# A change to a kernel

A Trainium2 kernel in raw Bass. Each change is traced through the code before it is run; then its result is given, and at the end why.

## The inputs

From the reference program:

~~~python
D_MODEL = 1024
BATCH = 1
SEQ = 256
DEPTH = 2
HEAD_DIM = 64
RET_DIM = D_MODEL // 4
RET_HEADS = RET_DIM // HEAD_DIM
RET_CHUNK = 128
SSD_DIM = D_MODEL // 2
SSD_HEADS = SSD_DIM // HEAD_DIM
SSD_GROUPS = 2
SSD_STATE = 64
SSD_CONV = 4
SSD_CHUNK = 128
SSD_CONV_DIM = SSD_DIM + 2 * SSD_GROUPS * SSD_STATE
SWA_DIM = D_MODEL // 4
SWA_HEADS = SWA_DIM // HEAD_DIM
SWA_KV_HEADS = 2
SWA_KV_DIM = SWA_KV_HEADS * HEAD_DIM
WINDOW = 128
REL_BUCKETS = 32
REL_MAX_DIST = WINDOW
MIX_DIM = RET_DIM + SSD_DIM + SWA_DIM
IN_SIZES = (RET_DIM, RET_DIM, RET_DIM, RET_DIM,
            SSD_DIM, SSD_CONV_DIM, SSD_HEADS,
            SWA_DIM, SWA_KV_DIM, SWA_KV_DIM)
IN_DIM = sum(IN_SIZES)
D_FF = 2816
N_EXPERTS = 8
TOP_K = 2
D_FF_EXPERT = 3584
N_DENSE = (DEPTH + 1) // 2
N_MOE = DEPTH // 2
DEEPNORM_ALPHA = (2 * DEPTH) ** 0.25
DEEPNORM_BETA = (8 * DEPTH) ** -0.25
LN_EPS = 1e-5
CHUNK = 64
N_MEM = 256
MLSTM_HEADS = 4
MLSTM_WIDTH = D_MODEL
QKV_BLOCK = 4
MLSTM_CONV = 4
def setup_inputs(seed=0):
    out = dict(first_inputs(seed))
    for name, value in second_inputs(seed + 1).items():
        if name != "x":
            out[name + "_2"] = value
    return out
def setup_inputs(seed=0):
    import zlib
    import numpy as np
    out = dict(_drawn_inputs(seed))
    spreads = {}
    factors = {'conv_b': 3.517,
     'ssd_norm_w': 2.783,
     'sinks': 7.304,
     'router_b': 4.965,
     'ml_conv_b_2': 3.308,
     'ml_norm_g_2': 6.043,
     'ml_skip_2': 8.0,
     'cv_ln_g_2': 4.883,
     'cv_ln_b_2': 5.718,
     'cv_b_pw_2': 3.518,
     'norm_x_2': 8.0,
     'norm_mem_2': 8.0,
     'norm_ffn_2': 2.706,
     'ffn_b_up_2': 2.691,
     'ffn_dw_b_2': 2.776,
     'final_norm_2': 2.786}
    for name, (base, spread) in spreads.items():
        noise = np.random.default_rng([zlib.crc32(name.encode()), seed]).standard_normal(out[name].shape)
        drawn = base * np.exp(spread * noise) if base else spread * noise
        out[name] = __import__('jax').numpy.asarray(drawn.astype(out[name].dtype))
    for name, factor in factors.items():
        out[name] = (out[name] * factor).astype(out[name].dtype)
    return out
~~~

## The kernel

This version passes the check below. Parts that the changes do not touch are left out, as marked.

~~~python
import math
import numpy as np
import concourse.bass as bass
from concourse import mybir
from contextlib import ExitStack
F32 = mybir.dt.float32
F32R = mybir.dt.float32r
I32 = mybir.dt.int32
ACT = mybir.ActivationFunctionType
ALU = mybir.AluOpType
AX = mybir.AxisListType.X
AP = bass.AP
D = 1024
S = 256
# ... lines 15 to 21 left out
NRAW = 4
NH = 3
USZ = 2048
ARENA = 16680
C_ID, C_INV, C_ONE, C_TRI, C_NEG, C_SW = 0, 128, 160, 288, 416, 672
# ... lines 27 to 41 left out
    half = 32
# ... lines 43 to 148 left out
class Signal:
    def __init__(self, sem, unit=1):
        self.sem, self.unit, self.n, self.total, self.at = sem, unit, 0, 0, {}
    def up(self, *step):
        self.n += self.unit
        self.total = max(self.total, self.n)
        if step:
            assert self.at.setdefault(step, self.n) == self.n, step
        return self.sem, self.unit
    def __call__(self, *step):
        return self.sem, self.at[step] if counted[0] else 1
    def last(self):
        return self.sem, self.n
    def all(self):
        return self.sem, max(self.total, 1)
# ... lines 164 to 169 left out
def view(ap, *dims):
    return AP(ap.tensor, ap.offset, [list(ap.ap[0])] + [list(d) for d in dims])
# ... lines 172 to 174 left out
def emit_program(nc, ctx, A, out):
# ... lines 176 to 182 left out
    HI = sb("HI", [128, NH, USZ], F32R)
# ... lines 184 to 186 left out
    X = sb("X", [128, 2, D])
    CST = sb("CST", [128, C_HOT])
    PC = sb("PC", [128, 12 * 128])
    AR = sb("AR", [128, ARENA])
    MOD = sb("MOD", [128, 2, 48])
    BT = sb("BT", [128, 4, 256])
# ... lines 193 to 196 left out
    PS = ctx.enter_context(nc.psum_tensor("PS", [128, 8, 512], F32))
    ident = CST[:, C_ID:C_ID + 128]
# ... lines 199 to 203 left out
    def ar(off, *shape):
        n = int(np.prod(shape))
        assert off + n <= ARENA, (off, shape)
        a = AR[:, off:off + n]
        if len(shape) == 2:
            a = a.rearrange("p (a b) -> p a b", a=shape[0])
        if len(shape) == 3:
            a = a.rearrange("p (a b c) -> p a b c", a=shape[0], b=shape[1])
        return a
# ... lines 213 to 224 left out
    RS, RSM, SQ, MHALF = sm(2), sm(2), sm(4), sm(1)
    dtb, alog, dsk = sm(2, 8), sm(2, 8), sm(2, 8)
    snk, rbias, mbg = sm(2, 4), sm(8), sm(2, 8)
# ... lines 228 to 230 left out
    SMT = sm(256)
    HSC, HSH = sm(8), sm(8)
    FLAG = sm(1).bitcast(I32)
    cst0, cst, hot, xin, small = sig("cst0", 16), sig("cst", 16), sig("hot", 16), sig("xin", 16), sig("small", 16)
# ... lines 235 to 241 left out
    raw = [sig(f"raw{i}", 16) for i in range(NRAW + 6)]
    ada_in = [sig(f"ada{i}", 16) for i in range(6)]
    hi, lo, used = sig("hi"), sig("lo"), sig("used")
    pe_fm, act_fm, dve_fm, act_ev, pe_tm = sig("pe_fm"), sig("act_fm"), sig("dve_fm"), sig("act_ev"), sig("pe_tm")
    pe_front, act_front, dve_front = sig("pe_front"), sig("act_front"), sig("dve_front")
    pe_ada, dve_ada = sig("pe_ada"), sig("dve_ada")
# ... lines 248 to 251 left out
    pe_two, act_two, dve_two, pool_two = sig("pe_two"), sig("act_two"), sig("dve_two"), sig("pool_two")
# ... lines 253 to 262 left out
    SROW, ONER, POSF = AR[0:1, 256:336], AR[0:1, 384:512], AR[0:1, 768:1024]
    POSI = AR[0:1, 512:768].bitcast(I32)
    pc_at, row_dmas, late_dmas, at_row, late_at = {}, [], [], 0, None
    for names, r, src in rows:
# ... lines 267 to 287 left out
    def pcols(name, n, i=0):
        o = pc_at[name] + i
        return PC[:, o:o + n]
    def modc(l, part, c):
        return MOD[:, l, 8 * part + c:8 * part + c + 1]
    mem_cols, early_cols = nc.dram_tensor("scr_mem", [128, 2048], F32), nc.dram_tensor("scr_keys", [5, 128, 512], F32)
    plan = stream_plan(A, mem_cols[:].rearrange("p (c n) -> p c n", c=8))
    CH = {}
# ... lines 296 to 299 left out
    halved = [i for i in range(len(plan)) if i not in whole]
    nth = {i: n for n, i in enumerate(halved)}
    moe_first, moe_last = CH["moe0g"][0], CH["moe7d"][-1]
    ring, slot_of, before, held = [0, 1], [], [], {}
# ... lines 304 to 306 left out
    for i in range(len(plan)):
# ... lines 308 to 317 left out
        else:
            slot_of.append(ring[0])
            ring.append(ring.pop(0))
        before.append(held.get(slot_of[i]))
        held[slot_of[i]] = i
    def size(i):
        return plan[i][1].shape[1] * plan[i][1].shape[2]
    def raw_at(i):
        if slot_of[i] < NRAW:
            return RAW[:, slot_of[i], 0:size(i)]
        o = EARLY_AT[slot_of[i]] if i in EARLY else 2048 * (slot_of[i] - NRAW)
        return AR[:, o:o + size(i)]
    def hi_of(i):
        return HI[:, nth[i] % NH, 0:size(i)].rearrange("p (c n) -> p c n", c=plan[i][1].shape[1])
    def lo_of(i):
        return LO[:, nth[i] % NH, 0:size(i)].rearrange("p (c n) -> p c n", c=plan[i][1].shape[1])
    cursor = {"hi": 0, "lo": 0}
    def load(s, i):
        if before[i] is not None:
            s.wait_ge(*(used if before[i] in whole else lo)(last_use.get(before[i], before[i])))
        elif slot_of[i] in (2, 3):
# ... lines 339 to 345 stand in the diff
            s.wait_ge(*dve_res("z", 1, 0, 1))
        s.dma_start(raw_at(i).rearrange("p (c n) -> p c n", c=plan[i][1].shape[1]), plan[i][1]).then_inc(
            *raw[slot_of[i]].up(i))
    def split_hi(a):
        n = cursor["hi"]
        cursor["hi"] += 1
        if n < len(halved):
            i = halved[n]
            a.wait_ge(*raw[slot_of[i]](i))
# ... lines 355 to 365 stand in the diff
            cursor["lo"] += 1
        else:
            z.then_inc(*dve_fm.up("half", i))
    def split_lo(v):
        m = cursor["lo"]
        cursor["lo"] += 1
        if m < len(halved):
            i = halved[m]
            n = size(i)
            v.wait_ge(*hi(i))
            v.tensor_tensor(LO[:, m % NH, 0:n], raw_at(i), HI[:, m % NH, 0:n].bitcast(F32), ALU.subtract).then_inc(
                *lo.up(i))
    def mm3(t, o, lh, ll, rh, rl, first, last):
        t.matmul(o, lh, rh, start=first, stop=False)
        t.matmul(o, lh, rl, start=False, stop=False)
        return t.matmul(o, ll, rh, start=False, stop=last)
    def mm_fm(t, i, bank, H, L, nb, kcs):
        w = plan[i][1].shape[2]
        m = min(w, 128)
        c, o = slice(m * nb, m * nb + m), PS[0:m, bank, 256 * nb:256 * nb + 256]
# ... lines 386 to 394 left out
    def mm_down(t, i, LH, LL, banks, first, last, finished=None):
# ... lines 396 to 411 left out
    def mm_down_pair(t, pair, LH, LL, banks, finished, between=None):
# ... lines 413 to 427 left out
    def pe_gemm_fm(t, key, H, L, banks, ready):
        for j, i in enumerate(CH[key]):
            b, nbs = banks[j % len(banks)], max(1, plan[i][1].shape[2] // 128)
            t.wait_ge(*lo(i))
            if j >= len(banks):
                t.wait_ge(*act_ev(key, j - len(banks)))
# ... lines 434 to 442 left out
    def pe_gemm_tm(t, key, H, L, banks, ready, between=None):
# ... lines 444 to 468 left out
    def turn(t, parts):
        for d, s_ in parts:
            n = s_.shape[0]
            z = t.transpose(d, s_, ident[0:n, 0:n])
        return z
    XF = ar(0, 8, 256)
    def pe_to_fm(t, tag, src, banks, half=None, order=(0, 1, 2, 3), ready=None):
        for n, cp in enumerate(order):
            b = banks[cp % len(banks)]
            if n >= len(banks):
                t.wait_ge(*dve_fm(tag, "lo", order[n - len(banks)]))
# ... lines 480 to 487 left out
        for _ in range(n):
            t.matmul(PS[:, bank, 0:256], ident, CST[:, C_ONE:C_ONE + 256], start=True, stop=True)
    def pe_rows_to_fm(t, tag, src, half, free=None, spare=5, amid=None):
        for tt in range(2):
# ... lines 492 to 495 left out
            for cp in range(4):
# ... lines 497 to 502 left out
                z = turn(t, [(PS[:, cp, 256 * ci + 128 * tt:256 * ci + 128 * tt + 128],
                              src[:, tt, 128 * (2 * cp + ci):128 * (2 * cp + ci) + 128]) for ci in range(2)])
                if tt:
                    z.then_inc(*pe_fm.up(tag, cp))
    def fm_bank(banks, cp, ci):
        return PS[:, banks[cp % len(banks)], 256 * ci:256 * ci + 256]
    def act_fm_scaled(a, tag, banks, H, scale, order=(0, 1, 2, 3)):
        for cp in order:
            a.wait_ge(*pe_fm(tag, cp))
            for ci in range(2):
                c = 2 * cp + ci
                z = a.activation(H[:, c, :], fm_bank(banks, cp, ci), ACT.Copy, scale=1.0 if scale(c) is None else scale(c))
            z.then_inc(*act_fm.up(tag, cp))
    def dve_fm_scaled(v, tag, banks, H, L, scale, order=(0, 1, 2, 3)):
        for cp in order:
            v.wait_ge(*act_fm(tag, cp))
            for ci in range(2):
                c = 2 * cp + ci
                h = H[:, c, :].bitcast(F32)
                if scale(c) is None:
                    z = v.tensor_tensor(L[:, c, :], fm_bank(banks, cp, ci), h, ALU.subtract)
# ... lines 524 to 531 stand in the diff
                z = a.activation(cols[:, c, :], fm_bank(banks, cp, ci), func, bias=bias(c), scale=scale(c))
            z.then_inc(*act_fm.up(tag, cp))
    def dve_fm_biased(v, tag, H, L, cols=XF, amid=None):
        for cp in range(4):
            if cp == 2 and amid:
                amid()
            cs = slice(2 * cp, 2 * cp + 2)
            v.wait_ge(*act_fm(tag, cp))
            v.tensor_copy(H[:, cs, :], cols[:, cs, :]).then_inc(*dve_fm.up())
            v.wait_ge(*dve_fm.last())
            v.tensor_tensor(L[:, cs, :], cols[:, cs, :], H[:, cs, :].bitcast(F32), ALU.subtract).then_inc(
                *dve_fm.up(tag, "lo", cp))
    def act_to_fm(a, tag, H, cols):
        for cp in range(4):
            a.wait_ge(*dve_fm(tag, "xf", cp))
            a.activation(H[:, 2 * cp:2 * cp + 2, :], cols[:, 2 * cp:2 * cp + 2, :], ACT.Copy).then_inc(*act_fm.up(tag, cp))
    def dve_lo_fm(v, tag, H, L, cp, cols):
        v.wait_ge(*act_fm(tag, cp))
        v.tensor_tensor(L[:, 2 * cp:2 * cp + 2, :], cols[:, 2 * cp:2 * cp + 2, :],
                        H[:, 2 * cp:2 * cp + 2, :].bitcast(F32), ALU.subtract).then_inc(*dve_fm.up(tag, "lo", cp))
    def pool_rsqrt(g, dst, src, eps, *step):
        g.tensor_scalar(dst, src, eps, None, ALU.add).then_inc(*pool_rs.up())
        g.wait_ge(*pool_rs.last())
        g.tensor_tensor(dst, dst, view(MHALF, [0, dst.shape[1]]), ALU.pow).then_inc(*pool_rs.up(*step))
    def act_softplus(a, sa, sv, tmps, *step, between=None):
# ... lines 557 to 560 left out
        a.activation(tt, tt, ACT.Exp, scale=-1.0).then_inc(*sa.up(*step, "exp"))
# ... lines 562 to 565 left out
    def dve_softplus(v, sa, sv, dst, src, sign, tmps, *step, between=(None, None)):
        x, tt, u, w, z = tmps
        v.tensor_scalar(x, src, sign, None, ALU.mult).then_inc(*sv.up(*step, "signed"))
# ... lines 569 to 591 left out
    ADA, ADA_OF, ADA_SUM = [], {}, ((0, 0, 16), (0, 16, 16), (0, 32, 8), (1, 0, 16), (1, 16, 16), (1, 32, 16), (0, 40, 8))
    STAGE = ([ar(8192 + 2048 * i, 2048) for i in range(4)], [RAW[:, 2, 0:1024], RAW[:, 2, 1024:2048]],
             [ar(8192, 2048), ar(10240, 2048)])
    SUMMED = (ar(2304, 2048), RAW[:, 3, :], RAW[:, 3, 0:1024], ar(12288, 2048), ar(14336, 2048), ar(12288, 2048),
              ar(5120, 1024))
    SAME_SUM = {2: 1, 5: 3}
    def ada_plan():
        last, stage_m = {}, [[], [], []]
        def step(n, stage, parts):
            m, slots = len(ADA), STAGE[stage]
            k = len(stage_m[stage])
            ADA.append((n, parts, (0, 4, 0)[stage] + k % len(slots), slots[k % len(slots)],
                        stage_m[stage][k - len(slots)] if k >= len(slots) else None, last.get((n, parts[0][1]))))
            stage_m[stage].append(m)
            last[n, parts[0][1]] = ADA_OF[n] = m
# ... lines 607 to 618 left out
    ada_plan()
    ADA1 = 32
    def ada_load(s, m):
        n, parts, sl, slot, prev, _ = ADA[m]
# ... lines 623 to 629 stand in the diff
        s.dma_start(slot.rearrange("p (c n) -> p c n", n=cols) if len(parts) > 1 else slot,
                    A["w_ada"][l][128 * k:128 * k + r, o:o + cols].rearrange("(c p) n -> p c n", p=128) if len(parts) > 1
                    else A["w_ada"][l][128 * k:128 * k + r, o:o + cols]).then_inc(*ada_in[sl].up(m))
    def ada_step(v, m):
        n, parts, sl, slot, _, before_ = ADA[m]
        v.wait_ge(*ada_in[sl](m))
        for i, (k, c0, cols) in enumerate(parts):
            o, src = SUMMED[n][:, c0:c0 + cols], slot[:, cols * i:cols * i + cols]
            if k == 0:
                if n in SAME_SUM:
                    v.wait_ge(*pe_ada("sum", SAME_SUM[n]))
                v.wait_ge(*dve_front("c"))
                z = v.tensor_scalar(o, src, pcol("c", 0), None, ALU.mult)
            else:
# ... lines 644 to 649 stand in the diff
            z = t.matmul(PS[:, bank, at + j:at + j + 128], SUMMED[n][:, 128 * j:128 * j + 128], ones, start=True, stop=True)
        z.then_inc(*pe_ada.up("sum", n))
    def dve_ada_sum(v, n, bank, at=0):
        l, q0, r = ADA_SUM[n]
        v.wait_ge(*pe_ada("sum", n))
        z = v.tensor_tensor(MOD[:, l, q0:q0 + r], PS[:, bank, at:at + r], pcols(f"b_ada{l}", r, q0), ALU.add)
        for q in (8, 16, 32, 40):
            if q0 <= q < q0 + r:
                z.then_inc(*dve_ada.up())
                v.wait_ge(*dve_ada.last())
                z = v.tensor_scalar(MOD[:, l, q:q + 8], MOD[:, l, q:q + 8], 1.0, None, ALU.add)
        z.then_inc(*dve_ada.up("mod", n))
# ... lines 662 to 669 left out
            s.dma_start(X[:, k, :], A["x"][0, 128 * k:128 * k + 128, :]).then_inc(*xin.up())
    def sp_tables(s):
        s.dma_start(CST[:, C_TRI:C_HOT], A["cst"][:, C_TRI:C_HOT]).then_inc(*cst.up())
    def pe_front_program(t):
# ... lines 674 to 681 stand in the diff
            z = t.matmul(PS[:, 2, 128 + k:129 + k], POSF[:, 128 * k:128 * k + 128], ONER[:, 0:1], start=True, stop=True)
# ... lines 683 to 700 stand in the diff
    RB = ar(4352, 4, 384)
    scr = nc.dram_tensor("scr_bias", [4, 128, 384], F32)
    def act_front_program(a):
        for n, (tile, dst, src) in enumerate(row_dmas):
            if tile == 0:
                a.dma_start(dst, src).then_inc(*(par0 if n else c_in).up())
        a.dma_start(POSI, A["positions"]).then_inc(*small.up())
        o = 0
        for src, n in ((A["dt_bias"], 16), (A["a_log"], 16), (A["d_skip"], 16), (A["sinks"], 8), (A["router_b"], 8),
                       (A["ml_b_gate_2"], 16)):
            a.dma_start(SROW[:, o:o + n], AP(src.tensor, src.offset, [[n, 1], [1, n]])).then_inc(*small.up())
            o += n
        for tile, dst, src in row_dmas:
            if tile:
                a.dma_start(dst, src).then_inc(*par.up())
        a.wait_ge(*dve_front("ones"))
        a.dma_start(relb[0:32, :], A["rel_bias"]).then_inc(*hot.up())
        a.dma_start(HOT[0:33, :], A["cst"][0:33, C_HOT:C_N]).then_inc(*hot.up())
        a.wait_ge(*pe_front("param", 0))
        a.activation(PC[:, 8:128], PS[:, 0, 8:128], ACT.Copy).then_inc(*act_front.up("param", 0))
        a.wait_ge(*pe_front("small"))
        a.activation(posf, PS[:, 2, 128:130], ACT.Copy)
        a.activation(view(dtb, [1, 80]), PS[:, 2, 0:80], ACT.Copy).then_inc(*act_front.up("small"))
        a.wait_ge(*act_front.last())
        a.activation(alog, alog, ACT.Exp).then_inc(*act_front.up("alog"))
        a.wait_ge(*pe_front("param", 1))
        a.activation(PC[:, 128:late_at], PS[:, 1, 0:late_at - 128], ACT.Copy).then_inc(*act_front.up("param", 1))
# ... lines 728 to 735 stand in the diff
        a.activation(COS, ang, ACT.Sin, scale=0.5).then_inc(*act_front.up("cos"))
    def act_bias_out(a):
        a.wait_ge(*act_front("bias", 3))
        a.dma_start(scr[:].rearrange("h p n -> p h n"), RB).then_inc(*bias_out.up())
    def act_bias_in(a):
        a.wait_ge(*bias_out.all())
# ... lines 742 to 744 left out
    def pool_rotary(g):
        g.wait_ge(*act_front("small"))
        g.wait_ge(*cst0.all())
# ... lines 748 to 756 left out
        c2 = float((np.array([2 * math.pi - c1], np.float32).view(np.uint32) & np.uint32(0xFFFFF000)).view(np.float32)[0])
# ... lines 758 to 763 left out
        g.tensor_scalar(ang, ang, math.pi, -math.pi, ALU.min, ALU.max).then_inc(*pool_mix.up("angle"))
    def dve_front_program(v):
        v.memset(ONER, 1.0)
# ... lines 767 to 781 stand in the diff
        v.wait_ge(*dve_front.last())
        v.tensor_scalar(COS, COS, -2.0, 1.0, ALU.mult, ALU.add).then_inc(*dve_front.up("rotary"))
    def act_late_params(a, n):
        if n == 0:
            a.wait_ge(*dve_fm(("f", 0), "lo", 3))
            a.dma_start(WR[:, :, :], A["router_w"][0].rearrange("(c p) n -> p c n", p=128)).then_inc(*misc.up())
        for dst, src in late_dmas[n::7]:
            a.dma_start(dst, src).then_inc(*par_late.up())
    def pe_late_params(t, g):
        if g == 0:
            t.wait_ge(*par_late.all())
        if g == 2:
            t.wait_ge(*act_front("late", 0))
        turn(t, [(PS[:, 2 + g % 2, 128 * (i - 4 * g):128 * (i - 4 * g) + r], PR2(i)[0:r, :])
                 for i in range(4 * g, min(4 * g + 4, 10)) for r in (min(128, late_n - 128 * i),)]).then_inc(
            *pe_front.up("late", g))
    def act_late_columns(a, parts):
        for g in parts:
            o, n = late_at + 512 * g, min(512, late_n - 512 * g)
            a.wait_ge(*pe_front("late", g))
            a.activation(PC[:, o:o + n], PS[:, 2 + g % 2, 0:n], ACT.Copy).then_inc(*act_front.up("late", g))
    def pe_rows(t, tag, cols, bank=0):
# ... lines 804 to 806 left out
    def act_rows(a, tag, dst, bank=0):
        for h in range(2):
            a.wait_ge(*pe_res("rows", tag, h))
            a.activation(dst[:, 512 * h:512 * h + 512], PS[:, bank + h, :], ACT.Copy).then_inc(*act_res.up("rows", tag, h))
# ... lines 811 to 854 left out
    def dve_combine(v, l, j):
        nl, sc, sh = ((0, 32, 24), (1, 8, 0), (1, 32, 24))[2 * l + j]
        v.tensor_tensor(HSC, pcols(f"ln_g{l}{j}", 8), MOD[:, nl, sc:sc + 8], ALU.mult)
        v.tensor_tensor(HSH, pcols(f"ln_b{l}{j}", 8), MOD[:, nl, sc:sc + 8], ALU.mult).then_inc(*dve_res.up())
        v.wait_ge(*dve_res.last())
        v.tensor_tensor(HSH, HSH, MOD[:, nl, sh:sh + 8], ALU.add).then_inc(*dve_res.up("combined", l, j))
# ... lines 861 to 879 left out
    def halves(a):
        return a.rearrange("p (t h) -> p t h", t=2)
    def pe_mixer1(t, l):
        if l == 0:
            t.wait_ge(*xin.all())
            t.wait_ge(*act_front("bias", 3))
# ... lines 886 to 1060 left out
        t.wait_ge(*dve_ada("mod", 4 if l else 1))
# ... lines 1062 to 1079 left out
        if l == 1:
# ... lines 1081 to 1083 left out
            t.wait_ge(*dve_ada("mod", 5))
# ... lines 1085 to 1092 left out
    FIRST_BANKS = [4, 5, 0, 1]
    MIX_BANKS = (2, 3, 0, 1)
    LGB = (6, 3, 7, 2)
    def act_mixer1(a, l):
# ... lines 1097 to 1108 left out
        def ev_xs(c):
            a.wait_ge(*pe_mix("xs", l, c))
            if l and c == 0:
                a.wait_ge(*mem_out.all())
# ... lines 1113 to 1118 left out
            a.wait_ge(*dve_mix("e8", l, 4 * g + 3))
            a.activation(E8[:, 4 * g:4 * g + 4, :], E8[:, 4 * g:4 * g + 4, :], ACT.Exp).then_inc(*act_mix.up("e8", l, g))
        def first_x():
            a.wait_ge(*pool_mix("pad", l))
# ... lines 1123 to 1129 stand in the diff
        if l == 1:
            split_hi(a)
        else:
            act_bias_out(a)
# ... lines 1134 to 1173 left out
        for cp in range(2):
# ... lines 1175 to 1198 left out
        def squares(k):
            a.wait_ge(*dve_mix("gated", l, k))
            for g in range(2):
                z = a.activation(SQR[:, k, 256 * g:256 * g + 256], XS[:, k, 256 * g:256 * g + 256], ACT.Square,
                                 scale=1.0 / 16, accum_out=m4[:, 2 * k + g:2 * k + g + 1])
# ... lines 1204 to 1439 left out
    def pe_ffn(t, key, tag, free_g, free_u, done, before_end, paired=False):
        n = 0
        for p in range(N_PAIRS + 1):
            if p < N_PAIRS:
                for half, nm in ((0, "g"), (1, "u")):
                    i, b = CH[key + nm][p], (p % 2) * 2 + half
                    first = key == "ffn" and p + half == 0
# ... lines 1447 to 1503 left out
        for cp in range(4):
# ... lines 1505 to 1510 left out
        for cp in range(4):
# ... lines 1512 to 1666 left out
    def pe_router(t):
        t.wait_ge(*act_two("memory", "router"))
        i, cols = CH["ek"][0], raw_cols(CH["mf"][0])
# ... lines 1670 to 1721 left out
        for cp in range(2):
# ... lines 1723 to 1782 left out
        v.tensor_tensor(GG, GG, view(den2, [1, 2], [0, 8]), ALU.mult).then_inc(*dve_moe.up("gates"))
# ... lines 1784 to 1863 left out
        a.activation(LB1, LB1, ACT.Copy, scale=ALPHA).then_inc(*act_moe.up("bias"))
# ... lines 1865 to 1976 left out
        for half in range(2):
# ... lines 1978 to 2159 left out
    def pe_rest_body(t):
        t.wait_ge(*dve_moe("y", 7, 1))
        i = 0
        for x in range(NEXP):
# ... lines 2164 to 2171 left out
            turn(t, [(PS[:, 2, 128 * k:128 * k + 128], G1[:, k, :]) for k in range(2)]).then_inc(*pe_rest.up("turn", x))
            t.wait_ge(*act_rest("turn", x))
            for b_ in range(7):
# ... lines 2175 to 2185 left out
                turn(t, [(PS[:, 3, 128 * j:128 * j + 128], H1[:, 128 * j:128 * j + 128]) for j in range(4)]).then_inc(
# ... lines 2187 to 2205 left out
    def act_rest_body(a):
        a.wait_ge(*dve_moe("y", 7, 1))
        for x in range(NEXP):
# ... lines 2209 to 2212 left out
            a.wait_ge(*pe_rest("turn", x))
            a.activation(GT1, PS[:, 2, 0:256], ACT.Copy).then_inc(*act_rest.up("turn", x))
# ... lines 2215 to 2242 left out
    U = BT[:, :, :].rearrange("p h n -> p (h n)")
    WB = U[:, 0:192].rearrange("p (j n) -> p j n", j=6)
    WF_AT = (13056, 8960)
    WF = [ar(o, 768) for o in WF_AT]
    WM = lambda l, part: 192 + 128 * l + 64 * (part == "m")
# ... lines 2248 to 2258 left out
    GA, SPF, CSF, Gc, NM, DN = [SMT[:, 16 * i:16 * i + 16] for i in range(6)]
    soft = [SMT[:, 96 + 16 * i:112 + 16 * i] for i in range(5)]
    EE, ROWS = ar(4336, 4, 384), ar(5872, 2, 256)
    GR, MR = ROWS[0:4, 0, :], ROWS[0:4, 1, :]
# ... lines 2263 to 2268 stand in the diff
    UT = ar(14600, 2, 1024)
    YC = ar(0, 8, 256)
    QTx = ar(10504, 8, 256)
# ... lines 2272 to 2276 left out
    def act_small(a, m):
        l, j, i = m // 15, m % 15 // 4, m % 15 % 4
        if j < 3:
# ... lines 2280 to 2282 left out
            a.dma_start(view(AR[i::4, WF_AT[l] + 32 * j:WF_AT[l] + 32 * j + 1], [96, 8], [1, 32]),
# ... lines 2284 to 2289 left out
    def dve_fold(v, m):
        l, j = m // 4, m % 4
        if m == 0:
            v.wait_ge(*small_in.all())
        if j < 3:
            part = view(WF[l][:, 32 * j:32 * j + 1], [96, 8], [8, 4], [1, 8])
            v.tensor_tensor(part, part, view(WB[:, 3 * l + j, :], [4, 8], [1, 4], [0, 8]), ALU.mult).then_inc(*dve_moe.up())
        else:
# ... lines 2298 to 2300 left out
            v.tensor_reduce(view(U[:, WM(l, "m"):WM(l, "m") + 1], [8, 8], [1, 8]), view(WF[l][:, 64:65], [96, 8], [1, 8], [8, 4]),
                            AX, ALU.add).then_inc(*dve_moe.up("fold", l))
# ... lines 2303 to 2310 left out
    def pool_rms(g, *step, dst=RS):
        g.wait_ge(*act_two("square", *step))
        g.tensor_tensor(dst, view(SQ, [2, 2]), view(SQ[:, 1:2], [2, 2]), ALU.add).then_inc(*pool_rs.up())
# ... lines 2314 to 2333 left out
    def pe_layer2(t, l):
        ready = lambda tag: lambda q: dve_fm((tag, l), "lo", q)
        places = fm_places(l)
        def chunk(key, j, H, L, first=None, middle=None):
            i, (b, prev) = CH[key][j], places[key, j]
            t.wait_ge(*lo(i))
            if prev:
                t.wait_ge(*act_ev(*prev))
            if first:
                for q in range(4):
                    t.wait_ge(*first(q))
# ... lines 2345 to 2350 left out
        def values_rows(q):
# ... lines 2352 to 2360 left out
            z.then_inc(*pe_two.up("vt", q, l))
        def product(j, cp, src, off, earlier):
            b = 2 + cp % 2
            t.wait_ge(*earlier)
            for ci in range(2):
                c = 2 * cp + ci
                z = t.matmul(PS[:, b, 256 * ci:256 * ci + 256], bd[j][:, c, :], src[:, c, off:off + 256], start=True,
# ... lines 2368 to 2379 stand in the diff
            pe_keys_begun(t, CH["ek"][4], MF, 2, 4)
        pe_to_fm(t, ("n1", l), XN, [4, 5, 6, 7], lambda nb: dve_two("normed", nb, "mix", l))
        if l == 0:
            pe_keys_ended(t, CH["ek"][2], raw_cols(CH["mf"][1]), 2, 6)
        else:
            pe_keys_ended(t, CH["ek"][4], MF, 2, 4)
        chunk(f"in2{l}m", 0, X1H, X1L, first=ready("n1"))
# ... lines 2387 to 2395 left out
        gates("m", XM, 3, True, False)
# ... lines 2397 to 2402 left out
        for cp in range(2):
            product(0, cp, XC, 0, act_two("xc", l))
        chunk(f"in2{l}a", 3, X1H, X1L)
        for cp in range(2, 4):
            product(0, cp, XC, 0, act_two("qkv", 0, cp - 2, l))
        chunk(f"in2{l}g", 3, X1H, X1L)
        gates("c", XC, 0, False, True)
# ... lines 2410 to 2415 stand in the diff
            if h == 2:
                t.wait_ge(*dve_two("gatesum", l))
            for c in (2 * h, 2 * h + 1):
                t.matmul(PS[:, SB[h], 0:256], KF[:, c, 0:128], QF[:, c, :], start=(c == 2 * h), stop=(c == 2 * h + 1))
# ... lines 2420 to 2422 left out
            z.then_inc(*pe_two.up("scores", h, l))
# ... lines 2424 to 2427 left out
        t.matmul(PS[:, 2, 8:16], tri, SPF[:, 8:16], start=False, stop=True).then_inc(*pe_two.up("cumsum", l))
        def gate_rows():
            t.wait_ge(*dve_two("g", l))
            turn(t, [(PS[0:4, 3, 128 * k:128 * k + 128], Gc[:, 4 * k:4 * k + 4]) for k in range(2)]).then_inc(
                *pe_two.up("grow", l))
        def highest(hs):
            for h in hs:
                if h == 2:
                    t.wait_ge(*dve_two("norm", l))
                t.matmul(PS[:, 3 - h // 2, 256 * (h % 2):256 * (h % 2) + 256], view(ident[0:4, h:h + 1], [0, 128]), MR,
                         start=True, stop=True).then_inc(*pe_two.up("maxall", h, l))
        chunk(f"in2{l}z", 1, X1H, X1L, middle=gate_rows)
        t.wait_ge(*dve_two("maxrow", l))
        turn(t, [(PS[:, 2, 16 + 4 * k:20 + 4 * k], MR[:, 128 * k:128 * k + 128]) for k in range(2)]).then_inc(
# ... lines 2442 to 2444 left out
        def values():
# ... lines 2446 to 2451 left out
            z.then_inc(*pe_two.up("den", l))
# ... lines 2453 to 2465 left out
        def keys(j):
            b, prev = places[f"xk{l}", j]
            t.wait_ge(*act_ev(*prev))
            pe_keys(t, CH[f"xk{l}"][j], MF, b)
        def rows_of_values(j, b, n0=0, n1=16):
            i = CH[f"xv{l}"][j]
            if n0 == 0:
                t.wait_ge(*raw[slot_of[i]](i))
# ... lines 2474 to 2489 left out
        for cp in range(4):
# ... lines 2491 to 2514 left out
        for h in range(4):
# ... lines 2516 to 2519 left out
            z.then_inc(*pe_two.up("xs", h, l))
        rows_of_values(3, 0, 4, 14)
        for h in range(4):
# ... lines 2523 to 2530 left out
            turn(t, [(PS[:, b, 256 * n_ + 128 * k:256 * n_ + 128 * k + 128],
                      P4[:, h, 256 * k + 128 * n_:256 * k + 128 * n_ + 128])
                     for n_ in range(2) for k in range(2)]).then_inc(*pe_two.up("xpt", h, l))
        t.wait_ge(*act_ev(f"xv{l}", 3))
        for h in range(4):
# ... lines 2536 to 2541 left out
            z.then_inc(*pe_two.up("xo", h, l))
# ... lines 2543 to 2559 left out
    def act_layer2(a, l):
        places = fm_places(l)
        def ev_bias(key, j, dst, func, name, off, pad=0):
# ... lines 2563 to 2572 left out
        def ev_vt(q):
            a.wait_ge(*pe_two("vt", q, l))
            a.activation(VT[:, q // 2, 512 * (q % 2):512 * (q % 2) + 512], PS[:, 4 + q % 2, :], ACT.Copy).then_inc(
                *act_two.up("vt", q, l))
        def ev_qkv(j, cp, dst):
            a.wait_ge(*pe_two("qkv", j, cp, l))
# ... lines 2579 to 2588 left out
        def first_taps(j):
            a.wait_ge(*dve_two("glu", j, l))
            for c in (2 * j, 2 * j + 1):
                z = a.activation(UC[:, c, :], UP[:, c, 0:256], ACT.Identity, bias=pcol(f"cv_dw_b{l}", c),
                                 scale=pcol(f"cv_dw_w{l}", c))
# ... lines 2594 to 2597 left out
        act_squares(a, X, xn, lambda q: dve_two("ffnx", q, 0) if l else dve_res("x", 1, 1, q), "mix", l,
                    amid=None if l else first_keys)
# ... lines 2600 to 2607 left out
        def ev_m(j):
            ev_bias(f"in2{l}m", j, XM, ACT.Identity, f"b_in{l}", 0, 3)
            a.wait_ge(*act_ev(f"in2{l}m", j))
            for c in (2 * j, 2 * j + 1):
                z = a.activation(XC[:, c, :], XM[:, c, 0:256], ACT.Identity, bias=pcol(f"ml_conv_b{l}", c),
                                 scale=pcol(f"ml_conv_w{l}", c))
# ... lines 2614 to 2633 left out
        ev_qkv(0, 0, QF[:, 0:2, :])
        ev_qkv(0, 1, QF[:, 2:4, :])
        ev_a(3)
        first_taps(2)
# ... lines 2638 to 2643 stand in the diff
        act_softplus(a, act_two, dve_two, soft, "soft", l)
        a.wait_ge(*keys_out(4 if l else 2))
        for j in range(2):
            ev_bias(f"in2{l}z", j, SZ2, ACT.Silu, f"b_in{l}", 8)
# ... lines 2648 to 2655 left out
        a.wait_ge(*pe_two("den", l))
# ... lines 2657 to 2659 left out
        for c in range(8):
            z = a.activation(XC[:, c, :], XC[:, c, :], ACT.Copy, scale=pcol(f"ml_skip{l}", c))
# ... lines 2662 to 2666 left out
        for j in range(2):
            ev_bias(f"in2{l}s", j, GS, ACT.Sigmoid, f"b_in{l}", 32)
            split_hi(a)
            if j == 0:
                a.wait_ge(*dve_two("heads", l))
                for i in range(8):
                    k, h = i // 4, i % 4
                    z = a.activation(HT[:, k, 256 * h:256 * h + 256], PS[:, SB[h], 256 * k:256 * k + 256], ACT.Identity,
                                     bias=HB8[:, i:i + 1], scale=HS8[:, i:i + 1])
# ... lines 2676 to 2692 left out
        def ev_ut(cp):
            a.wait_ge(*pe_two("ut", cp, l))
# ... lines 2695 to 2697 left out
        for cp in range(4):
# ... lines 2699 to 2709 left out
        for _ in range(3):
# ... lines 2711 to 2718 left out
        for h in range(4):
            a.wait_ge(*dve_two("xmax", h, l))
            for k in range(2):
                z = a.activation(P4[:, h, 256 * k:256 * k + 256], PS[:, 4 + h, 256 * k:256 * k + 256], ACT.Exp,
                                 bias=ngx[:, 2 * h + k:2 * h + k + 1], scale=0.0625,
                                 accum_out=denx[:, 2 * h + k:2 * h + k + 1])
            z.then_inc(*act_two.up("xexp", h, l))
        for h in range(4):
            if h == 2:
                ev_values(3, 0)
            a.wait_ge(*pe_two("xpt", h, l))
            a.activation(PTx[:, h, :], PS[:, 2 + h % 2, :], ACT.Copy).then_inc(*act_two.up("xpt", h, l))
        for h in range(4):
            a.wait_ge(*pe_two("xo", h, l))
            a.activation(X2H[:, 2 * h:2 * h + 2, :], PS[:, h, :].rearrange("p (c n) -> p c n", c=2),
                         ACT.Copy).then_inc(*act_two.up("xo", h, l))
        for _ in range(3):
# ... lines 2736 to 2765 left out
    def dve_layer2(v, l):
# ... lines 2767 to 2773 left out
        def build(j):
            v.tensor_tensor(view(bd[j], [128, 8], [4, 32], [1, 4]), view(WB[:, 3 * l + j, :], [4, 8], [0, 32], [1, 4]),
                            view(CST[:, C_BD:C_BD + 32], [0, 8], [1, 32], [0, 4]), ALU.mult).then_inc(
# ... lines 2777 to 2794 left out
        v.wait_ge(*small_in.all())
# ... lines 2796 to 2821 left out
        conv_taps(10)
        glu(2)
        split_lo(v)
        conv_taps(10)
# ... lines 2826 to 2834 stand in the diff
        conv_taps(14)
        v.wait_ge(*pe_two("cumsum", l))
        v.tensor_copy(CSF, PS[:, 2, 0:16]).then_inc(*dve_two.up())
        v.wait_ge(*dve_two.last())
        v.tensor_tensor(gates4(Gc), halves(GA)[:, :, 0:4], halves(CSF)[:, :, 4:8], ALU.add).then_inc(*dve_two.up("g", l))
        conv_taps(6)
        v.wait_ge(*pe_two("grow", l))
# ... lines 2842 to 2845 left out
        v.wait_ge(*pe_two("maxcol", l))
        v.tensor_tensor(gates4(NM), halves(CSF)[:, :, 4:8], PS[:, 2, 16:24].rearrange("p (t h) -> p t h", t=2),
                        ALU.subtract).then_inc(*dve_two.up("norm", l))
        def logs(h):
            b, o = 3 - h // 2, 256 * (h % 2)
            v.wait_ge(*pe_two("maxall", h | 1, l))
# ... lines 2852 to 2859 left out
        for h in range(4):
            v.wait_ge(*pe_two("scores", h, l))
# ... lines 2862 to 2873 left out
        for h in range(4):
            v.wait_ge(*pe_two("values", h, l))
# ... lines 2876 to 2883 left out
        v.tensor_tensor(VR8, view(MV8[:, 1:2], [2, 8]), DN[:, 0:8], ALU.mult).then_inc(*dve_two.up())
# ... lines 2885 to 2890 left out
        v.scalar_tensor_tensor(HB8, view(MV8, [2, 8]), -1.0, HS8, ALU.mult, ALU.mult).then_inc(*dve_two.up("heads", l))
# ... lines 2892 to 2898 left out
        for cp in range(4):
# ... lines 2900 to 2968 left out
        for _ in range(3):
# ... lines 2970 to 2974 left out
        for _ in range(4):
# ... lines 2976 to 3003 left out
        for _ in range(2):
# ... lines 3005 to 3054 left out
    def pool_final(g):
        for k in range(2):
            first, both = SQ[:, 2 * k:2 * k + 1], RS[:, k:k + 1]
# ... lines 3058 to 3255 left out
def kernel(**inputs):
# ... lines 3257 to 3266 left out
    A["cst"] = nc.dram_tensor("in_cst_dram", a.shape, mybir.dt.float32, kind="ExternalInput").ap()
# ... lines 3268 to 3271 left out
~~~

## The check

Each version is built for the chip and then run in the instruction-level simulator with its race detector on. The run must end, and the outputs must be finite and agree with the reference within bounds. A version can fail by a data race, a semaphore race, a deadlock, NaN or inf, wrong values, a read of memory that it has not written, or a refusal by the build. The simulator fills memory that was never written with NaN and refuses most reads of bytes that still belong to an earlier tile. The race detector takes semaphore waits and drains, with what follows from them, as order. Queue order serves between TensorE's matmuls and transposes, except in the row-tile case below; on another engine it does not order a compute instruction's write after an earlier compute instruction's read, whatever the distance. It also counts as data races, when nothing orders them, two engines on one PSUM bank and 32-partition quadrant, reads included; two matmuls from different row tiles of one tiling mode into one bank and quadrant; and two Pool instructions in which different Q7 cores both read or both write the same 16 partitions, the cores being counted from each operand's start partition. A wait on an engine's compute instruction covers its earlier compute instructions. Most reads of SBUF or PSUM bytes last written under another tensor's name are refused, padding included.

## Change 1, to the kernel above

~~~diff
--- before.py
+++ after.py
@@ -339,7 +339,7 @@
             s.wait_ge(*dve_ada("step", ADA1 - 1))
             s.wait_ge(*pe_ada("sum", 2))
         elif slot_of[i] == NRAW + 4:
-            s.wait_ge(*dve_ada("step", 7))
+            s.wait_ge(*pe_ada("front", 7))
         if i == CH["mf"][0]:
             s.wait_ge(*mem_out.all())
         if slot_of[i] == NRAW and before[i] is None:
@@ -355,11 +355,24 @@
             if n >= NH:
                 a.wait_ge(*used(halved[n - NH]))
             a.activation(HI[:, n % NH, 0:size(i)], raw_at(i), ACT.Copy).then_inc(*hi.up(i))
+    def split_hi_half(a, part):
+        n = cursor["hi"]
+        i, h = halved[n], size(halved[n]) // 2
+        if part == 0:
+            a.wait_ge(*raw[slot_of[i]](i))
+            if n >= NH:
+                a.wait_ge(*used(halved[n - NH]))
+        z = a.activation(HI[:, n % NH, h * part:h * part + h], raw_at(i)[:, h * part:h * part + h], ACT.Copy)
+        if part:
+            z.then_inc(*hi.up(i))
+            cursor["hi"] += 1
+        else:
+            z.then_inc(*act_fm.up("halfhi", i))
     def split_lo_half(v, part):
         i, m = halved[cursor["lo"]], cursor["lo"]
         n = size(i) // 2
         cs = slice(n * part, n * part + n)
-        v.wait_ge(*hi(i))
+        v.wait_ge(*(act_fm("halfhi", i) if i == CH["in0x"][0] and not part else hi(i)))
         z = v.tensor_tensor(LO[:, m % NH, cs], raw_at(i)[:, cs], HI[:, m % NH, cs].bitcast(F32), ALU.subtract)
         if part:
             z.then_inc(*lo.up(i))
@@ -524,8 +537,10 @@
                 else:
                     z = v.scalar_tensor_tensor(L[:, c, :], fm_bank(banks, cp, ci), scale(c), h, ALU.mult, ALU.subtract)
             z.then_inc(*dve_fm.up(tag, "lo", cp))
-    def act_fm_biased(a, tag, banks, func, scale, bias, cols=XF):
+    def act_fm_biased(a, tag, banks, func, scale, bias, cols=XF, amid=None):
         for cp in range(4):
+            if cp == 2 and amid:
+                amid()
             a.wait_ge(*pe_fm(tag, cp))
             for ci in range(2):
                 c = 2 * cp + ci
@@ -623,7 +638,7 @@
         l, q, _ = ADA_SUM[n]
         k, c0, cols = parts[0]
         if prev is not None:
-            s.wait_ge(*dve_ada("step", prev))
+            s.wait_ge(*(pe_ada("front", prev) if n == 0 else dve_ada("step", prev)))
         elif m == ADA1:
             s.wait_ge(*dve_res("z", 0, 0, 1))
         o, r = 128 * q + c0, 128 * len(parts)
@@ -644,6 +659,34 @@
                 v.wait_ge(*(dve_ada.last() if i else dve_ada("step", before_)))
                 z = v.scalar_tensor_tensor(o, src, pcol("c", k), o, ALU.mult, ALU.add)
             z.then_inc(*(dve_ada.up("step", m) if i + 1 == len(parts) else dve_ada.up()))
+    FCOL = ar(2304, 512)
+    def pe_front_step(t, m):
+        _, parts, sl, slot, _, _ = ADA[m]
+        t.wait_ge(*ada_in[sl](m))
+        if m == 0:
+            t.wait_ge(*dve_front("c"))
+        for half, bank in ((0, 7), (1, 3)):
+            for j in range(4):
+                z = t.matmul(PS[32 * j:32 * j + 32, bank, 0:256], view(PC[:, m:m + 1], [0, 32]),
+                             slot[:, 512 * j + 256 * half:512 * j + 256 * half + 256], start=(m == 0), stop=(m == 7))
+        z.then_inc(*pe_ada.up("front", m))
+    def pe_front_turn(t):
+        t.wait_ge(*act_front("fcol"))
+        t.wait_ge(*dve_front("fcol"))
+        turn(t, [(PS[:, 7, 128 * n:128 * n + 128], FCOL[:, 128 * n:128 * n + 128]) for n in range(4)]).then_inc(
+            *pe_ada.up("fturned"))
+    def act_front_columns(a):
+        a.wait_ge(*pe_ada("front", 7))
+        a.activation(FCOL[:, 0:256], PS[:, 7, 0:256], ACT.Copy).then_inc(*act_front.up("fcol"))
+    def dve_front_columns(v):
+        v.wait_ge(*pe_ada("front", 7))
+        v.tensor_copy(FCOL[:, 256:512], PS[:, 3, 0:256]).then_inc(*dve_front.up("fcol"))
+    def dve_front_sum(v):
+        v.wait_ge(*pe_ada("fturned"))
+        v.tensor_tensor(MOD[:, 0, 0:16].rearrange("p (j n) -> p j n", j=4), view(PS[:, 7, 0:1], [32, 4], [128, 4]),
+                        pcols("b_ada0", 16).rearrange("p (j n) -> p j n", j=4), ALU.add).then_inc(*dve_ada.up())
+        v.wait_ge(*dve_ada.last())
+        v.tensor_scalar(MOD[:, 0, 8:16], MOD[:, 0, 8:16], 1.0, None, ALU.add).then_inc(*dve_ada.up("mod", 0))
     def pe_ada_sum(t, n, bank, at=0):
         t.wait_ge(*dve_ada("step", ADA_OF[n]))
         for j in range(ADA_SUM[n][2]):
@@ -674,8 +717,12 @@
         t.wait_ge(*cst0.all())
         t.wait_ge(*c_in.all())
         turn(t, [(PS[:, 3, 0:8], PR[0:8, 0, :])]).then_inc(*pe_front.up("c"))
+        pe_front_step(t, 0)
         t.wait_ge(*par0.all())
         turn(t, [(PS[:, 0, 0:128], PR[:, 0, :])]).then_inc(*pe_front.up("param", 0))
+        pe_front_step(t, 1)
+        pe_front_step(t, 2)
+        pe_front_step(t, 3)
         t.wait_ge(*dve_front("posrow"))
         t.matmul(PS[:, 2, 0:80], ONER, SROW, start=True, stop=True)
         for k in range(2):
@@ -683,18 +730,21 @@
         z.then_inc(*pe_front.up("small"))
         t.wait_ge(*par.all())
         turn(t, [(PS[:, 1, 0:late_at - 128], PR[0:late_at - 128, 1, :])]).then_inc(*pe_front.up("param", 1))
+        pe_front_step(t, 4)
         t.wait_ge(*hot.all())
         for h in range(4):
             if h == 3:
                 t.wait_ge(*act_front("bias", 0))
             t.matmul(PS[:, 4 + h % 3, 0:384], view(relb[0:33, h:h + 1], [0, 128]), HOT[0:33, :], start=True,
                      stop=True).then_inc(*pe_front.up("bias", h))
-        for m, n in ((5, 6), (6, 5)):
-            t.wait_ge(*dve_ada("step", m))
-            for _ in range(n):
-                t.matmul(PS[:, 3, 0:128], ident, ident, start=True, stop=True)
+            if h == 1:
+                pe_front_step(t, 5)
+        pe_front_step(t, 6)
+        for _ in range(6):
+            t.matmul(PS[:, 2, 0:128], ident, ident, start=True, stop=True)
+        pe_front_step(t, 7)
+        pe_front_turn(t)
         t.wait_ge(*one_in.all())
-        pe_ada_sum(t, 0, 7)
     ang = ar(2048, 2, 32)
     kk = ar(2112, 2, 32)
     turns = ar(2176, 2, 32)
@@ -728,8 +778,9 @@
         for h in range(4):
             a.wait_ge(*pe_front("bias", h))
             a.activation(RB[:, h, :], PS[:, 4 + h % 3, 0:384], ACT.Copy).then_inc(*act_front.up("bias", h))
+        act_front_columns(a)
         split_hi(a)
-        split_hi(a)
+        split_hi_half(a, 0)
     def act_rotary(a):
         a.wait_ge(*pool_mix("angle"))
         a.activation(SIN, ang, ACT.Sin).then_inc(*act_front.up("sin"))
@@ -767,15 +818,13 @@
         v.memset(relb[0:64, :], 1.0).then_inc(*dve_front.up("ones"))
         v.wait_ge(*pe_front("c"))
         v.tensor_copy(PC[:, 0:8], PS[:, 3, 0:8]).then_inc(*dve_front.up("c"))
-        for m in range(8):
-            ada_step(v, m)
-            if m == 2:
-                v.wait_ge(*small.all())
-                v.tensor_copy(POSF, POSI).then_inc(*dve_front.up("posrow"))
-        split_lo(v)
+        v.wait_ge(*small.all())
+        v.tensor_copy(POSF, POSI).then_inc(*dve_front.up("posrow"))
+        dve_front_columns(v)
+        split_lo(v)
+        v.wait_ge(*act_front("param", 0))
+        dve_front_sum(v)
         split_lo_half(v, 0)
-        v.wait_ge(*act_front("param", 0))
-        dve_ada_sum(v, 0, 7)
     def dve_cosine(v):
         v.wait_ge(*act_front("cos"))
         v.tensor_tensor(COS, COS, COS, ALU.mult).then_inc(*dve_front.up())
@@ -1123,7 +1172,8 @@
             ev_x(0)
         if l == 0:
             a.wait_ge(*dve_ada("mod", 0))
-            act_fm_biased(a, ("h", 0), FIRST_BANKS, ACT.Identity, lambda c: modc(0, 1, c), lambda c: modc(0, 0, c))
+            act_fm_biased(a, ("h", 0), FIRST_BANKS, ACT.Identity, lambda c: modc(0, 1, c), lambda c: modc(0, 0, c),
+                          amid=lambda: split_hi_half(a, 1))
         else:
             a.wait_ge(*dve_res("combined", 0, 1))
             act_fm_biased(a, ("h", 1), [0, 1, 2, 3], ACT.Identity, lambda c: HSC[:, c:c + 1], lambda c: HSH[:, c:c + 1])
@@ -2263,6 +2313,7 @@
     HT = VT
     MV8, R8s, ST8 = SMT[:, 96:112], SMT[:, 112:120], SMT[:, 176:224].rearrange("p (a b) -> p a b", a=8)
     VR8, HS8, HB8 = SMT[:, 224:232], SMT[:, 232:240], SMT[:, 240:248]
+    GCOL = ar(15632, 256)
     MF = ar(12552, 8, 256)
     KT, VM = ar(4336, 8, 256), ar(6408, 2, 1024)
     YM, GT = SZ2, ar(8456, 8, 256)
@@ -2368,12 +2419,15 @@
                              stop=True)
             z.then_inc(*pe_two.up("qkv", j, cp, l))
         def gates(part, src, off, first, last):
-            for k in range(2):
-                for c in range(8):
-                    o = WM(l, part) + 8 * c
-                    z = t.matmul(PS[:, 6 + k, 0:128], src[:, c, off + 128 * k:off + 128 * k + 128], U[:, o:o + 128],
-                                 start=first and c == 0, stop=last and c == 7)
+            for c in range(8):
+                o, j = WM(l, part) + 8 * c, 32 * (c % 4)
+                z = t.matmul(PS[j:j + 32, 6, 0:256], U[:, o:o + 32], src[:, c, off:off + 256], start=first and c < 4,
+                             stop=last and c > 3)
             z.then_inc(*pe_two.up("gates", part, l))
+        def turn_gates():
+            t.wait_ge(*act_two("gatecols", l))
+            turn(t, [(PS[:, 7, 128 * k:128 * k + 128], GCOL[:, 128 * k:128 * k + 128]) for k in range(2)]).then_inc(
+                *pe_two.up("gateturn", l))
         if l == 0:
             t.wait_ge(*act_ev("ek", 1))
         else:
@@ -2410,6 +2464,8 @@
         t.wait_ge(*dve_two("bd", 1, l))
         for cp in range(4):
             product(1, cp, XC, 0, act_two("qkv", 1, cp - 2, l) if cp > 1 else act_two("qkv", 0, cp + 2, l))
+            if cp == 1:
+                turn_gates()
         t.wait_ge(*act_two("vt", 3, l))
         for h in range(4):
             t.wait_ge(*act_two("qkv", 1, h, l))
@@ -2638,6 +2694,8 @@
         ev_qkv(0, 2, QF[:, 4:6, :])
         ev_qkv(0, 3, QF[:, 6:8, :])
         ev_g(3)
+        a.wait_ge(*pe_two("gates", "c", l))
+        a.activation(GCOL, PS[:, 6, 0:256], ACT.Copy).then_inc(*act_two.up("gatecols", l))
         for cp in range(4):
             ev_qkv(1, cp, KF[:, 2 * cp:2 * cp + 2, :])
         first_taps(3)
@@ -2826,9 +2884,11 @@
         split_lo(v)
         conv_taps(10)
         glu(3)
-        v.wait_ge(*pe_two("gates", "c", l))
-        v.tensor_tensor(halves(GA), PS[:, 6:8, 0:8], view(mbg[:, l, :], [0, 2], [1, 8]),
-                        ALU.add).then_inc(*dve_two.up("gatesum", l))
+        v.wait_ge(*pe_two("gateturn", l))
+        v.tensor_reduce(halves(GA), view(PS[:, 7, 0:1], [128, 2], [1, 8], [32, 4]), AX, ALU.add).then_inc(*dve_two.up())
+        v.wait_ge(*dve_two.last())
+        v.tensor_tensor(halves(GA), halves(GA), view(mbg[:, l, :], [0, 2], [1, 8]), ALU.add).then_inc(
+            *dve_two.up("gatesum", l))
         v.wait_ge(*dve_two.last())
         dve_softplus(v, act_two, dve_two, SPF, GA, -1.0, soft, "soft", l,
                      between=(lambda: (split_lo(v), conv_taps(10)), lambda: conv_taps(4)))
~~~

### Trace

1. Hunks in order.
- `load`: slot NRAW+4 waits `pe_ada("front", 7)` instead of DVE step 7.
- `split_hi_half`: a weight chunk's HI copy goes in two halves on ACT, with a new `act_fm` step "halfhi". `split_lo_half` may wait on it.
- `act_fm_biased` gains `amid`.
- `ada_load`: for n == 0 it waits `pe_ada("front", prev)`.
- New front functions: `FCOL` (AR 2304..2816), banks 7 and 3, MOD[:, 0, 0:16].
- `pe_front_program`: eight steps are interleaved, warm-ups move to bank 2, and `pe_ada_sum(t, 0, 7)` goes.
- ACT and DVE front programs are reordered; the DVE steps for m 0..7 go.
- `GCOL` (AR 15632..15888), `gates` in column tiles of bank 6, `turn_gates` into bank 7, an ACT copy, and a DVE reduce into GA.

2. Slots for n = 0. `ADA_SUM[0]` is (0, 0, 16), so 2048 columns per step and eight steps m = 0..7. Slots are AR 8192 + 2048·(m%4), on semaphores ada0..ada3. Load 4 waits "front" 0, load 5 waits 1, load 7 waits 3. PE waits `ada_in[0]` at 16 for m = 0 before load 4 can raise it to 32, so no wait is met by a foreign increment. Does a later n reach a removed `dve_ada("step", 0..7)`? With 1024-wide slots, n = 1 takes 16 steps and n = 2 takes 8; 8 + 16 + 8 = 32 = ADA1, so stage 0 holds only n = 0 and the other prevs are within their own stages. The body of `ada_plan` is left out, but the counts agree.

3. Front matmuls. lhsT is `view(PC[:, m:m + 1], [0, 32])`, K = 128 and M = 32; rhs is 256 fp32 columns; output is PS[32j:32j+32, bank, 0:256]. Start partitions 0, 32, 64, 96 are legal column tiles by the Trainium skill's TensorE page, and 256 columns fit a bank. Do four starts in one bank clear one another? The PSUM page puts the zero region at bank × written quadrants, so each j clears only its own. All matmuls use the full K = 128, so there is one row tile. Between m = 0 and m = 7 the other outputs go to banks 0, 2, 1 and 4..6, so the sums in 7 and 3 survive.

4. Bank 3 first holds the transposed c. DVE copies it to PC[:, 0:8] and raises "c"; PE waits `dve_front("c")` at m == 0 before writing bank 3. ACT's later write to PC[:, 8:128] is on other columns. Closed.

5. Warm-ups write PS[:, 2, 0:128]. ACT reads bank 2 at `posf` and `view(dtb, [1, 80])`. Is that ordered? PE passed `act_front("bias", 0)` at h == 3, and ACT issued both "small" reads before bias 0; the wait covers earlier ACT instructions. Closed.

6. Turning the sums. ACT copies bank 7 to FCOL[:, 0:256], DVE copies bank 3 to FCOL[:, 256:512], both after "front" 7; PE waits both "fcol" steps before rewriting bank 7. All 128 rows are written. FCOL[32j + r, c] = sum[512j + c]. The transpose puts sum[512j + 128n + p] at PS[p, 7, 128n + 32j]. The read view [32, 4], [128, 4] runs j then n, and MOD column 4j + n is 128(4j + n) = 512j + 128n. Check j = 3, n = 2: column 14, start 1792 = 1536 + 256. MOD 8:16 then gets + 1 after a wait. b_ada0 in PC is covered by `act_front("param", 0)`. One PSUM input only.

7. FCOL's place: 2304..2816 lies in the old `SUMMED[0]`, above `turns` (2176..2240) and below RB (4352). Its PE read precedes "fturned", hence "mod" 0, so anything waiting for mod 0 stays ordered. Users of 8192..16384 on ACT and DVE now follow their own wait for "front" 7, and SP waits the same for NRAW+4. Pool's waits are left out.

8. Front deadlock? PE front 0 needs c and load 0. Front 1..3 need par0 and loads. "posrow" on DVE needs only "c" and `small`, which ACT issues early. At h == 3 PE needs ACT bias 0, which needs bias 0, both params and "small". Front 7 needs load 7, which needs front 3. ACT and DVE wait for front 7 only afterwards. DVE's `split_lo` follows ACT's first `split_hi`. No cycle.

9. Halved chunk. ACT does chunk n = 0 whole and half 0 of n = 1; half 1 comes in `amid` at cp == 2 of ("h", 0). DVE raises mod 0 before half 0 of LO, and ACT's act_fm_biased waits mod 0, so neither blocks the other. Is n = 1 `CH["in0x"][0]`? The plan is left out; if it were not, DVE would wait for full `hi(i)`, which ACT reaches using mod 0 already raised and PE transposes into four distinct banks. Still no cycle. DVE's half 1 waits the full `hi(i)`, and PE waits `lo(i)` before it reads the second half, so that half of HI is complete; the first half is behind DVE's "half", which follows ACT's "halfhi".

10. `gates`. lhsT = U[:, o:o+32], output PS[j:j+32, 6, 0:256] with j = 32(c % 4). Part "m" starts at c = 0..3, one per quadrant, and c = 4..7 accumulate; part "c" accumulates all and stops at c = 4..7. Rows j..j+7 hold the gates. Rows j+8..j+31 come from neighbouring columns of U. Could these be unwritten? For l = 1, part "m", c = 7 the columns are 440..472; U is BT, and 448..472 lie past the folded weights. Those rows now travel through GCOL and a transpose. The removed form read U[:, o:o + 128], here 440..568, so the new read is a subset; BT was the layer-1 bias table over [4, 256], under the same name. Its write is in lines left out, so this rests on finite table values. The reduce reads only g = 0..7 of each 32.

11. Transposed layout: PS[token, 7, 128k + 32j + g]. The view [128, 2], [1, 8], [32, 4] sums j, and `halves(GA)` is [2, 8]. The bias add waits `dve_two.last()`. Each c is counted once per part. Correct.

12. Banks 6 and 7. The old gates held both until "gatesum"; now bank 6 is read by ACT after `pe_two("gates", "c")`, and PE waits "gatecols" before the turn. Scores at h == 2 wait "gatesum", which follows DVE's bank 7 read and, through the turn, ACT's bank 6 read. The product matmuls between use banks 2 and 3. No collision.

13. Cycle around `turn_gates`? It follows product(1, 1), which needs qkv 0,2 and 0,3 on ACT; "gatecols" is issued after those and before `ev_qkv(1, ...)`. DVE now waits "gateturn", which is behind PE's wait for `dve_two("bd", 1, l)`. Does DVE build bd 1 after it? Scores and "cumsum" already needed bd 1, and between the gate sum and `pe_two("cumsum", l)` DVE prints only the softplus with its conv taps and `split_lo`, so the build is earlier. `glu(3)` needs ACT's `ev_g(3)`, before "gatecols". No cycle.

14. GCOL lies inside UT (14600..16648). `ev_ut` waits `pe_two("ut", ...)`, later on PE than the GCOL turn, so the overwrite is ordered. For l = 1, layer 0's UT readers are finished before its norm input. What else lies there is in lines left out.

15. Weighing: values and indices agree, every bank handover is waited on, and no cycle shows. The riskiest new access is GCOL in the shared arena, ordered after by `t.wait_ge(*act_two("gatecols", l))` and UT's wait; earlier tenants of that space are unseen. The forecast is a pass, with that overlap as the residual risk of a race.

Verdict before the run: it passes the check (chance of passing: 82 in 100).

### Result

The version passed the check. It also gave the right result on a Trainium2 chip.

## Why change 1 passed

A near version failed with a data race:

~~~text
PsumBankConflict: PSUM bank conflict (core 0): Activation READ(PS) and the earlier DVE READ(PS) both use PSUM bank 7, partitions 0-31, and nothing orders them: the earlier instruction is DVE instruction #5 and engine Activation is only synchronized with DVE instructions through #4.
Prior Instruction I-3097 : DVE TensorCopy wait:S[pe_ada]>=8 out=[dt.float32@AR_set+2560:[[16680, 128], [1, 256]]] in=[dt.float32@PS_set+3840:[[4096, 128], [1, 256]]]  update:S[dve_front]++1
[cut]
~~~

From that version to this one:

~~~diff
--- before.py
+++ after.py
@@ -666,7 +666,8 @@
         if m == 0:
             t.wait_ge(*dve_front("c"))
-        for j in range(4):
-            z = t.matmul(PS[32 * j:32 * j + 32, 7, :], view(PC[:, m:m + 1], [0, 32]), slot[:, 512 * j:512 * j + 512],
-                         start=(m == 0), stop=(m == 7))
+        for half, bank in ((0, 7), (1, 3)):
+            for j in range(4):
+                z = t.matmul(PS[32 * j:32 * j + 32, bank, 0:256], view(PC[:, m:m + 1], [0, 32]),
+                             slot[:, 512 * j + 256 * half:512 * j + 256 * half + 256], start=(m == 0), stop=(m == 7))
         z.then_inc(*pe_ada.up("front", m))
     def pe_front_turn(t):
@@ -680,5 +681,5 @@
     def dve_front_columns(v):
         v.wait_ge(*pe_ada("front", 7))
-        v.tensor_copy(FCOL[:, 256:512], PS[:, 7, 256:512]).then_inc(*dve_front.up("fcol"))
+        v.tensor_copy(FCOL[:, 256:512], PS[:, 3, 0:256]).then_inc(*dve_front.up("fcol"))
     def dve_front_sum(v):
         v.wait_ge(*pe_ada("fturned"))
@@ -741,5 +742,5 @@
         pe_front_step(t, 6)
         for _ in range(6):
-            t.matmul(PS[:, 3, 0:128], ident, ident, start=True, stop=True)
+            t.matmul(PS[:, 2, 0:128], ident, ident, start=True, stop=True)
         pe_front_step(t, 7)
         pe_front_turn(t)
~~~

The easiest place to break was the pair of copies that empty the front sums. `act_front_columns` on ACT and `dve_front_columns` on DVE both wait only for `pe_ada("front", 7)`, so nothing orders one against the other.

The line that keeps this right is `for half, bank in ((0, 7), (1, 3)):`, with DVE reading `PS[:, 3, 0:256]` and ACT reading `PS[:, 7, 0:256]`. In the near version all sums lay in bank 7 and DVE read `PS[:, 7, 256:512]`. The message names that `TensorCopy` (I-3097, output at AR 2560 = 2304 + 256, input at 3840 = 7·512 + 256) against an ACT read of bank 7, likely the copy in `act_front_columns`.

The rule comes from the message and from the PSUM page of the Trainium skill: two engines in one bank and quadrant collide, disjoint columns and two reads included. The page measured ScalarE and VectorE reads colliding on trn2; no chip run of the near version is shown.

One further line completes the move. The six warm-ups went to `PS[:, 2, 0:128]`; left in bank 3 with `start=True` they would have overwritten the first 128 columns of the second half's sums before step 7. `pe_front_turn`, the same in both versions, waits for both "fcol" steps before it rewrites bank 7.

The trace in hindsight. Step 6 decided it: it puts ACT on bank 7 and DVE on bank 3 and has PE wait for both copies. It did not ask whether the two reads could collide; that two-reader risk was left unranked, and step 15 named GCOL instead.

Step 15 is false in "earlier tenants of that space are unseen": `SUMMED` prints `ar(14336, 2048)`, columns 14336 to 16384, which contain GCOL's 15632 to 15888. Step 14's "What else lies there is in lines left out" is false for the same reason.

Step 10's "layer-1 bias table" rested on lines left out, as did step 2's claim that stage 0 holds only n = 0 and step 12's use of `SB`. The pass settles for the simulator the overlap doubt on GCOL and shows that the extra columns of U did no harm; the right result on the chip agrees.

To carry over. When an accumulator is emptied by two engines after the same wait and nothing orders one read against the other, check that their PSUM reads lie in different banks or quadrants, since disjoint columns of one bank do not suffice; then check that nothing else, warm-up matmuls included, writes the newly taken bank between the first matmul of the sums and the reads.
